# A change to a kernel

A Trainium2 kernel in Tile for eight cores. Each change is traced through the code before it is run; then its result is given, and at the end why.

## The inputs

From the reference program:

~~~python
D_MODEL = 1024
BATCH = 1
SEQ = 512
DEPTH = 2
GRID_W = 64
CTX_LEN = 256
ROPE_DIM = 64
ROPE_BASE = 10000.0
EPS = 1e-6
HG_HEADS = 4
HG_DIM = 128
HG_W = HG_HEADS * HG_DIM
MLA_HEADS = 4
MLA_NOPE = 128
MLA_ROPE = ROPE_DIM
MLA_V = 128
MLA_Q_RANK = 384
MLA_KV_RANK = 256
DA_HEADS = 4
DA_DIM = ROPE_DIM
DA_V = 2 * DA_DIM
RT_HEADS = 4
RT_K = ROPE_DIM
RT_V = 128
MLP_HIDDEN = 4 * D_MODEL
CHUNK = 64
Q_BLOCK = 128
ADA_STD = 0.5
N_EVEN = (DEPTH + 1) // 2
N_ODD = DEPTH // 2
A_SPLITS = (HG_W, HG_W, HG_W, HG_W, HG_W, MLA_Q_RANK, MLA_KV_RANK, MLA_ROPE)
C_SPLITS = (DA_HEADS * 2 * DA_DIM, DA_HEADS * 2 * DA_DIM, DA_HEADS * DA_V,
            RT_HEADS * RT_K, RT_HEADS * RT_K, RT_HEADS * RT_V, RT_HEADS * RT_V)
A_IN = sum(A_SPLITS)
C_IN = sum(C_SPLITS)
MIX_W = HG_W + MLA_HEADS * MLA_V
kernel_name = "hybrid_hgrn2_mla_diffattn_retnet_dit"
~~~

The reference program's inputs, by name, type and shape, before any split over the cores:

~~~text
x: bfloat16 [1, 512, 1024]
c: bfloat16 [1, 1024]
ctx: bfloat16 [1, 256, 1024]
c_ctx: bfloat16 [1024]
ada_w: bfloat16 [2, 1024, 6144]
ada_b: bfloat16 [2, 6144]
norm_w: bfloat16 [2, 2, 1024]
w_o: bfloat16 [2, 1024, 1024]
mlp_w1: bfloat16 [2, 1024, 4096]
mlp_w2: bfloat16 [2, 4096, 1024]
a_w_in: bfloat16 [1, 1024, 3264]
hg_lb: bfloat16 [1, 2, 512]
hg_norm: bfloat16 [1, 128]
mla_q_norm: bfloat16 [1, 384]
mla_kv_norm: bfloat16 [1, 256]
mla_w_uq: bfloat16 [1, 384, 768]
mla_w_ukv: bfloat16 [1, 256, 1024]
mla_qk_q: bfloat16 [1, 192]
mla_qk_k: bfloat16 [1, 192]
c_w_in: bfloat16 [1, 1024, 3072]
da_lambda: bfloat16 [1, 4, 64]
da_qk_q: bfloat16 [1, 64]
da_qk_k: bfloat16 [1, 64]
da_subln: bfloat16 [1, 128]
rt_decay: bfloat16 [1, 2, 4]
rt_norm: bfloat16 [1, 128]
~~~

## The kernel

This version passes the check below. Parts that the changes do not touch are left out, as marked.

~~~python
import math
import numpy as np
import ml_dtypes
import concourse.bass as bass
from concourse import mybir
BF = mybir.dt.bfloat16
F32 = mybir.dt.float32
F16 = mybir.dt.float16
ACT = mybir.ActivationFunctionType
ALU = mybir.AluOpType
AX = mybir.AxisListType
ALL = ("core_a", "core_b", "hbm")
GROUPS = [list(range(8))]
EPS = 1e-6
NAT = [0, 1, 2, 4, 3, 5]
def input_shard_spec():
    return {
        "norm_w": (None, None, ALL),
        "w_o": (None, None, ALL),
        "mlp_w1": (None, None, ALL),
        "mlp_w2": (None, ALL, None),
    }
def _tables():
    t = np.arange(128)
    lv = [64, 32, 16, 8, 4, 2, 1]
    M = np.zeros((128, 8, 128), np.float32)
    K = np.zeros((128, 8, 128), np.float32)
# ... lines 28 to 36 left out
    TK = (t[:, None] > t[None]).astype(np.float32)
    TK = np.concatenate([TK, np.ones((128, 1), np.float32), np.zeros((128, 7), np.float32)], 1)
# ... lines 39 to 51 left out
    sgn = np.tile(np.repeat([-1.0, 1.0], 16), 2).astype(np.float32)
# ... lines 53 to 68 left out
def kernel(tc, ins, outs):
    nc = tc.nc
    V, S, PE, G, SP = nc.vector, nc.scalar, nc.tensor, nc.gpsimd, nc.sync
# ... lines 72 to 78 left out
    t_idf = nc.inline_tensor(np.eye(128).astype(np.float32), name="idf")
# ... lines 80 to 84 left out
    h_v, d_v = ps_v // 2, ps_v % 2
    from contextlib import ExitStack
    with ExitStack() as es:
# ... lines 88 to 92 left out
        def T(shape, dt, name, tag=None):
            return sb.tile(shape, dt, name=name, tag=tag or name)
        def M(shape, dt, name, tag=None):
            return cur[0].tile(shape, dt, name=name, tag=tag or name)
        def X(shape, dt, tag, bufs=None):
            return cur[1].tile(shape, dt, name=tag, tag=tag, **({"bufs": bufs} if bufs else {}))
        def W(shape, dt, tag, bufs=None):
            return wk.tile(shape, dt, name=tag, tag=tag, **({"bufs": bufs} if bufs else {}))
        def PA(dt=F32):
            return psa.tile([128, 512 if dt == F32 else 1024], dt, name="pa", tag="pa")
        def PB(dt=F32):
            return psb.tile([128, 1024 if dt == F32 else 2048], dt, name="pb", tag="pb")
# ... lines 105 to 111 left out
        idf = T([128, 128], F32, "idf_s")
# ... lines 113 to 116 left out
        def load_ada(l, s, eng):
            pp = ps_sp if eng is SP else ps_act
            eng.dma_start(out=ada[l][s], in_=ins["ada_w"][l].rearrange("(k p) n -> p k n", p=128)[:, :, bass.ds(pp * 128 + s * 1024, 128)])
        xr = [T([128, 2, 1024], BF, f"xr{p}", f"R4{p}") for p in range(3)]
        xin = ins["x"][0].rearrange("(a b p) f -> b p a f", b=2, p=128)
        S.dma_start(out=rows[0:8, :], in_=ins["c"][0].rearrange("(k p) -> k p", p=128))
        S.dma_start(out=rows[8:16, :], in_=ins["c_ctx"][:].rearrange("(k p) -> k p", p=128))
        S.dma_start(out=idb[:], in_=t_idb[:])
        S.dma_start(out=rows[16:20, :], in_=ins["norm_w"][:].rearrange("a b f -> (a b) f"))
        load_ada(0, 1, SP)
        load_ada(0, 0, SP)
        SP.dma_start(out=rows[20:32, :], in_=ins["ada_b"][:].rearrange("l (s f) -> (l s) f", f=1024)[:, bass.ds(ps_sp * 128, 128)])
        SP.dma_start(out=xr[0][:], in_=ins["ctx"][0].rearrange("(c p) f -> p c f", p=128))
        SP.dma_start(out=xr[1][:], in_=xin[0])
        SP.dma_start(out=xr[2][:], in_=xin[1])
# ... lines 132 to 134 left out
        SP.dma_start(out=idf[:], in_=t_idf[:])
        def in_weights(src):
            for dst, off in ((w_lat[:], lat_off), (w_hg[:, :, 0:128], 512 + d_sp * 512 + h_sp * 128),
                             (w_hg[:, :, 128:256], 1536 + h_sp * 128), (w_hg[:, :, 256:384], h_sp * 128), (w_hg[:, :, 384:512], 2048 + h_sp * 128)):
                V.tensor_copy(dst[:, 0, 0:1], src)
                SP.dma_start(out=dst, in_=awin[:, :, bass.ds(off, 128)])
# ... lines 141 to 166 left out
        def load_layer0():
            wos[0], w1s[0] = T([128, 8, 128], BF, "wo0"), T([128, 8, 512], BF, "w1_0")
            for t, name in ((wos, "w_o"), (w1s, "mlp_w1")):
                SP.dma_start(out=t[0][:], in_=ins[name][0].rearrange("(k p) n -> p k n", p=128))
# ... lines 171 to 173 left out
        w_ckv = T([128, 8, 448], BF, "w_ckv", "wa")
        w_cq = T([128, 8, 192], BF, "w_cq", "wc")
        w_cg = T([128, 8, 128], BF, "w_cg", "wb")
# ... lines 177 to 190 left out
        def table_loads(src):
            for t in (gr[:, 0, 0:1], gr[:, 1, 0:1], lamr[:, 0, 0:1], decr[:, 0:1], distt_s[:, 0:1]):
                V.tensor_copy(t, src)
            SP.dma_start(out=gr[:, 0, :], in_=ins["da_qk_q"][0].partition_broadcast(128))
            SP.dma_start(out=gr[:, 1, :], in_=ins["da_qk_k"][0].partition_broadcast(128))
            SP.dma_start(out=distt_s[:], in_=t_dist[bass.ds(d_sp, 1)].rearrange("a p f -> p (a f)"))
            SP.dma_start(out=lamr[:].rearrange("p a b -> p (a b)"), in_=ins["da_lambda"][0].rearrange("a b -> (a b)").partition_broadcast(128))
            SP.dma_start(out=decr[:], in_=ins["rt_decay"][0][:, bass.ds(h_sp, 1)].rearrange("a b -> (a b)").partition_broadcast(128))
# ... lines 199 to 205 left out
        def rstd(o, i, n):
            S.activation(o, i, ACT.Ln, bias=epsc[:], scale=1.0 / n)
            S.activation(o, o, ACT.Exp, scale=-0.5)
        def times_sigmoid(o, x, n):
            e = W([128, n], F32, "silu_e")
            S.activation(e[:], x, ACT.Exp, scale=-1.0)
            S.activation(e[:], e[:], ACT.Ln, bias=1.0)
            S.activation(e[:], e[:], ACT.Exp, scale=-1.0)
            V.tensor_tensor(o, x, e[:], ALU.mult)
        def silu(o, src, n):
            t = W([128, n], F32, "silu_t")
            V.tensor_scalar(t[:], src, -80.0, None, ALU.max)
            times_sigmoid(o, t[:], n)
        group = {}
        def open_group(bufs, n):
            group["cm"] = tc.collective(replica_groups=GROUPS, shared_outs=bufs, sems=n)
            group["cc"] = group["cm"].__enter__()
            group["i"] = 0
            group["open"] = []
        def arrive(dst):
            for e in list(group["open"]):
                if e[0] is dst:
                    e[1].wait_inc(e[2], e[3], acquire=[dst[:]], expected_ns=e[4])
                    group["open"].remove(e)
        def close_group():
            for e in list(group["open"]):
                arrive(e[0])
            group["cm"].__exit__(None, None, None)
        def bcast_all(tile, src, pat, rearr=False):
            cc, dst = group["cc"], tile[:]
            r = cc.sems[group["i"]]
            group["i"] += 1
            kw = {"rearrange": pat} if rearr else {"repeat": pat}
            inc = cc.remote_dma_broadcast_einops(dst, src, remote_sem=r, **kw)
            n = 1
            for d in dst.shape:
                n *= d
            group["open"].append((tile, cc, r, inc, 1500 + n * 2 // 330))
        def ag(dst, src):
            n = len(src.shape) - 1
            ax = " ".join("abcd"[:n])
            bcast_all(dst, src, f"R p {ax} -> S p R {ax}")
        def a2a(dst, src):
            n = len(src.shape) - 2
            ax = " ".join("abcd"[:n])
            bcast_all(dst, src, f"R p S {ax} -> S p R {ax}", rearr=True)
# ... lines 252 to 257 left out
        sub_s = T([128, 1], F32, "sub_s")
        cols2 = T([128, 32], F32, "cols2")
        lam_init = 0.8 - 0.6 * math.exp(-0.3 * 1)
        mod = [T([128, 6, 2], F32, f"mod{l}") for l in range(2)]
        amul = [T([128, 2, 2], F32, f"amul{l}") for l in range(2)]
        def mod_raw(l, ss):
            pm = PA()
            for s in ss:
                for k in range(8):
                    PE.matmul(pm[:, 2 * s:2 * s + 2], lhsT=ada[l][s][:, k, :], rhs=scT[:].rearrange("p (v k) -> p k v", v=2)[:, k, :], start=k == 0, stop=k == 7)
            a, b = ss[0], ss[-1] + 1
            V.tensor_tensor(mod[l][:, a:b, :], pm[:, 2 * a:2 * b].rearrange("p (s v) -> p s v", v=2),
                            cols[:, 20 + 6 * l + a:20 + 6 * l + b].unsqueeze(2).to_broadcast([128, b - a, 2]), ALU.add)
        def mod_derive(l, ss):
            if 5 in ss:
                V.tensor_scalar(g2x[l][:], mod[l][:, 5, :], 16.0, None, ALU.mult)
            for i in range(2):
                if 3 * i + 1 in ss:
                    V.tensor_scalar(amul[l][:, i, :], mod[l][:, 3 * i + 1, :], 1.0, cols[:, 16 + 2 * l + i:17 + 2 * l + i], ALU.add, ALU.mult)
        def modulation(l, ss):
            mod_raw(l, ss)
            mod_derive(l, ss)
        def load_ada1():
            t = T([128, 8, 4, 128], BF, "ada1b", "w2_0")
            ada[1] = [T([128, 8, 128], BF, f"ada1_{i}", f"adas{i}")[:] for i in range(2)] + [t[:, :, i] for i in range(4)]
            for s in range(6):
                load_ada(1, s, SP)
# ... lines 285 to 288 left out
        mods = T([128, 4], F32, "mods")
        V.tensor_copy(mods[:, 0:2], amul[0][:, 0, :])
        V.tensor_copy(mods[:, 2:4], mod[0][:, 0, :])
        ag(modg, mods[:])
        close_group()
        sh16 = T([128, 8, 2], F16, "sh16")
        in_weights(mods[:, 0:1])
        second_loads()
        def lanes(gens, width):
            gens, active = list(gens), []
            while gens or active:
                while gens and len(active) < width:
                    active.append(gens.pop(0))
                for g in list(active):
                    try:
                        next(g)
                    except StopIteration:
                        active.remove(g)
        xo = [T([128, 256], F32, f"xo{p}") for p in range(3)]
        xT = [T([128, 8, 256], BF, f"xT{p}", f"R3{p}") for p in range(3)]
        XH = [T([128, 8, 256], F16, f"XH{p}", f"R1{p}") for p in range(3)]
        rs0 = M([128, 6], F32, "rs0")
        Rb = M([128, 768], F32, "Rb")
        for p in range(3):
# ... lines 313 to 315 left out
            for hf in range(2):
# ... lines 317 to 320 left out
                V.tensor_copy(xT[p][:, 4 * hf:4 * hf + 4, :].rearrange("p a b -> p (a b)"), px[:])
            V.tensor_copy(xo[p][:], xT[p][:, bass.ds(ps_v, 1), :].rearrange("p a b -> p (a b)"))
        rstd(rs0[:], rs0[:], 1024)
        for p in range(3):
            pR = PA()
            for c in range(2):
                PE.matmul(pR[:, c * 128:c * 128 + 128], lhsT=rs0[:, 2 * p + c:2 * p + c + 1].to_broadcast([128, 128]), rhs=idf[:], start=True, stop=True)
            S.copy(Rb[:, p * 256:p * 256 + 256], pR[:, 0:256])
        whl = [W([128, 2, 8, 128], F16, "w2s") for v in range(2)]
        def lat_weights(v):
            for k in range(8):
                S.activation(whl[v][:, 0, k, :], w_lat[:, k, :], ACT.Copy, scale=modg[:, k, v:v + 1])
                V.scalar_tensor_tensor(whl[v][:, 1, k, :], w_lat[:, k, :], modg[:, k, v:v + 1], whl[v][:, 0, k, :], ALU.mult, ALU.subtract)
        def scale_x(p):
            v = 1 if p == 0 else 0
            for k in range(8):
                if k % 4 == 3:
                    S.activation(XH[p][:, k, :], xT[p][:, k, :], ACT.Copy, scale=modg[:, k, v:v + 1])
                else:
                    V.tensor_scalar(XH[p][:, k, :], xT[p][:, k, :], modg[:, k, v:v + 1], None, ALU.mult)
        V.tensor_copy(sh16[:], modg[:, :, 2:4])
# ... lines 342 to 344 left out
        def shift_zv():
            for v in range(2):
                pb = PA()
                for k in range(8):
                    PE.matmul(pb[:, 0:256], lhsT=sh16[:, k, v:v + 1].to_broadcast([128, 128]), rhs=w_hg[:, k, 0:256], start=k == 0, stop=k == 7)
                S.copy(bzv[:, v, :], pb[:, 0:256])
        bcol = M([128, 3, 2], F32, "bcol")
        def shift_col(i, ws):
            pb = PA()
            for k in range(8):
                PE.matmul(pb[:, 0:2], lhsT=ws[:, k, :], rhs=sh16[:, k, :], start=k == 0, stop=k == 7)
            V.tensor_copy(bcol[:, i, :], pb[:, 0:2])
        shift_col(0, w_lat[:])
        pr2 = PA(BF)
        PE.transpose(pr2[:, 0:32], rows2[:], idb[0:32, 0:32])
        V.tensor_copy(cols2[:], pr2[:, 0:32])
        V.tensor_scalar(sub_s[:], cols2[:, 7:8], 1.0 - lam_init, None, ALU.mult)
        latg = M([128, 1], F32, "latg")
        V.tensor_copy(latg[:], cols2[:, bass.ds(lat_gi, 1)])
        blg = M([128, 2], F32, "blg")
        V.tensor_scalar(blg[:], bcol[:, 0, :], latg[:], None, ALU.mult)
        def silu_b(o, src, R, i, v, n):
            t = W([128, n], F32, "silu_t")
            V.tensor_tensor(t[:], src, R, ALU.mult)
            V.tensor_scalar(t[:], t[:], bcol[:, i, v:v + 1], -80.0, ALU.add, ALU.max)
            yield
            times_sigmoid(o, t[:], n)
        def stat_start(xoa, sgt):
            sq = W([128, 256], BF, "nsq", 2)
            S.activation(sq[:], xoa, ACT.Square)
            pq = PA()
            for c in range(2):
                PE.matmul(pq[:, c:c + 1], lhsT=sq[:, c * 128:c * 128 + 128], rhs=ones_c[:], start=True, stop=True)
            ss = W([128, 2], F32, "nss", 3)
            V.tensor_copy(ss[:], pq[:, 0:2])
            ag(sgt, ss[:])
        def stat_end(sgt):
            arrive(sgt)
            tot = W([128, 2], F32, "ntot", 3)
            V.tensor_reduce(tot[:], sgt[:].rearrange("p r c -> p c r"), AX.X, ALU.add)
            rstd(tot[:], tot[:], 1024)
            pR = PA()
            for c in range(2):
                PE.matmul(pR[:, c * 128:c * 128 + 128], lhsT=tot[:, c:c + 1].to_broadcast([128, 128]), rhs=idf[:], start=True, stop=True)
            return pR
        def scale_send(xoa, l, i, p, hdst):
            v = 1 if p == 0 else 0
            hm = W([128, 256], F16, "nhm", 2)
            V.tensor_scalar(hm[:], xoa, amul[l][:, i, v:v + 1], None, ALU.mult)
            ag(hdst, hm[:])
        def norm_send(pR, xoa, l, i, p, hdst):
            v = 1 if p == 0 else 0
            xn = W([128, 256], F32, "nxn", 3)
            V.tensor_tensor(xn[:], pR[:, 0:256], xoa, ALU.mult)
            hm = W([128, 256], F16, "nhm", 2)
            V.tensor_scalar(hm[:], xn[:], amul[l][:, i, v:v + 1], mod[l][:, 3 * i, v:v + 1], ALU.mult, ALU.add)
            ag(hdst, hm[:])
        def rope_tab(dst_c, dst_s, cc, ssn, g, ns):
            V.tensor_tensor(dst_c, cc, g.unsqueeze(1).to_broadcast([128, ns, 64]), ALU.mult)
            gs = g.rearrange("p (a b c) -> p a b c", a=2, b=2)
            for b in range(2):
                for a in range(2):
                    o = a * 32 + b * 16
                    V.tensor_tensor(dst_s[:, :, o:o + 16], ssn[:, :, o:o + 16],
                                    gs[:, a, 1 - b, :].unsqueeze(1).to_broadcast([128, ns, 16]), ALU.mult)
        ropo = T([128, 2, 3, 64], F32, "ropo")
        mk_c = M([128, 6, 64], F32, "mk_c"); mk_s = M([128, 6, 64], F32, "mk_s")
        mq_c = M([128, 3, 64], F32, "mq_c"); mq_s = M([128, 3, 64], F32, "mq_s")
        def rope_tables():
            for p in range(3):
                V.tensor_copy(ropo[:, :, p, :], rope[:, :, bass.ds(d_v + 2 * p, 1), :].rearrange("p a b c -> p a (b c)"))
            rope_tab(mk_c[:], mk_s[:], rope[:, 0], rope[:, 1], gn[:, 1, 128:192], 6)
            rope_tab(mq_c[:], mq_s[:], ropo[:, 0], ropo[:, 1], gn[:, 0, 128:192], 3)
        LH = [T([128, 8, 256], F16, f"LH{p}", f"R4{p}") for p in range(3)]
        LL = [T([128, 8, 256], F16, f"LL{p}", f"R2{p}") for p in range(3)]
        LSQ = [M([128, 8, 2], F32, f"LSQ{p}") for p in range(3)]
        orx = [M([128, 8, 128], F16, f"orx{p}") for p in range(3)]
        open_group([t[:] for t in LH + LL + LSQ + orx], 12)
        qT = M([128, 768], F16, "hqT")
        kT = M([128, 768], F16, "hkT")
# ... lines 425 to 428 left out
        def lat_lane(p):
            v = 1 if p == 0 else 0
            pl = PA()
            for i in range(2):
# ... lines 433 to 436 left out
            yield
            sq = W([128, 256], BF, "nsq", 2)
            S.activation(sq[:], t[:], ACT.Square, bias=bcol[:, 0, v:v + 1])
            lm = X([128, 2, 256], F16, "kk")
            S.activation(lm[:, 0, :], t[:], ACT.Identity, scale=latg[:], bias=blg[:, v:v + 1])
            V.tensor_scalar(t[:], t[:], latg[:], blg[:, v:v + 1], ALU.mult, ALU.add)
            ag(LH[p], lm[:, 0, :])
            yield
            V.tensor_tensor(lm[:, 1, :], t[:], lm[:, 0, :], ALU.subtract)
            ag(LL[p], lm[:, 1, :])
            pq = PA()
            for c in range(2):
                PE.matmul(pq[:, c:c + 1], lhsT=sq[:, c * 128:c * 128 + 128], rhs=ones_c[:], start=True, stop=True)
            lsqm = X([128, 2], F32, "lsqm")
            V.tensor_copy(lsqm[:], pq[:, 0:2])
            ag(LSQ[p], lsqm[:])
        def hgp_lane(p):
            v = 1 if p == 0 else 0
            zt = X([128, 2, 128], F32, "kvs")
            for c in range(2):
# ... lines 457 to 459 left out
                r = rs0[:, 2 * p + c:2 * p + c + 1]
                V.scalar_tensor_tensor(zt[:, c, :], pz[:, 0:128], r, bzv[:, v, 0:128], ALU.mult, ALU.add)
                V.scalar_tensor_tensor(vN[:, 2 * p + c, :], pz[:, 128:256], r, bzv[:, v, 128:256], ALU.mult, ALU.add)
            yield
            z = zt[:]
            sl = slice(2 * p, 2 * p + 2)
            az = W([128, 2, 128], F32, "silu_e")
            S.activation(az[:], z, ACT.Abs)
            S.activation(az[:], az[:], ACT.Exp, scale=-1.0)
            S.activation(az[:], az[:], ACT.Ln, bias=1.0)
            gg = X([128, 2, 128], F32, "kkf")
            V.scalar_tensor_tensor(gg[:], z, 0.0, az[:], ALU.min, ALU.subtract)
            yield
            V.tensor_scalar(gN[:, sl, :], gg[:], -60000.0, None, ALU.max)
            V.tensor_tensor(gg[:], gg[:], z, ALU.subtract)
            S.activation(kN[:, sl, :], gg[:], ACT.Exp)
            yield
            pk = PA(F16)
            for c in range(2):
                PE.transpose(pk[:, c * 128:c * 128 + 128], kN[:, 2 * p + c, :], idh[:])
            S.copy(kT[:, p * 256:p * 256 + 256], pk[:, 0:256])
        def hgq_lane(p):
            v = 1 if p == 0 else 0
            pq = PA()
            for k in range(8):
                PE.matmul(pq[:, 0:256], lhsT=w_hg[:, k, 256:384], rhs=XH[p][:, k, :], start=k == 0, stop=k == 7)
            yield from silu_b(qT[:, p * 256:p * 256 + 256], pq[:, 0:256], Rb[:, p * 256:p * 256 + 256], 1, v, 256)
        def gate_lane(p):
            v = 1 if p == 0 else 0
            pg = PA()
            for k in range(8):
                PE.matmul(pg[:, 0:256], lhsT=w_hg[:, k, 384:512], rhs=XH[p][:, k, :], start=k == 0, stop=k == 7)
            yield from silu_b(gT[:, p, :], pg[:, 0:256], Rb[:, p * 256:p * 256 + 256], 2, v, 256)
        KV = M([128, 6, 128], F32, "KV")
        DEC = M([128, 6], F32, "DEC")
        QH = M([128, 6, 128], F16, "QH")
# ... lines 496 to 533 left out
        SIN = M([128, 6, 128], F16, "SIN")
        state = [None]
        def hg_states(i0, i1):
# ... lines 537 to 539 left out
            A_ = [0, 1, 2, 4, 3, 5]
            B_ = [1, 0, 5, 3, 4, 2]
# ... lines 542 to 549 left out
        YG = [None] * 3
        Y = [T([128, 2, 128], F16, f"Y{p}") for p in range(3)]
# ... lines 552 to 566 left out
        def hg_out(p):
# ... lines 568 to 576 left out
            R = X([128, 128], F32, "oR")
# ... lines 578 to 580 left out
            V.tensor_tensor(Y[p][:, 0, :], of[:], gT[:, p, bass.ds(d_v * 128, 128)], ALU.mult)
        def rope_apply(dst, x, tc_, ts_, n, w, tag):
            t2 = X([128, n, w], F32, tag + "2")
            V.tensor_tensor(dst, x, tc_, ALU.mult)
            xs = x.rearrange("p n (a b c) -> p n a b c", b=2, c=16)
            t2s = t2[:].rearrange("p n (a b c) -> p n a b c", b=2, c=16)
            tss = ts_.rearrange("p n (a b c) -> p n a b c", b=2, c=16)
            for b in range(2):
                V.tensor_tensor(t2s[:, :, :, b, :], xs[:, :, :, 1 - b, :], tss[:, :, :, b, :], ALU.mult)
            V.tensor_tensor(dst, dst, t2[:], ALU.add)
        LT = M([128, 6, 2], F32, "LT")
# ... lines 592 to 597 left out
        def rstd_q():
            q6 = X([128, 3, 2], F32, "q6", 1)
            for p in range(3):
                V.tensor_reduce(q6[:, p, :], LSQ[p][:, 0:3, :].rearrange("p r c -> p c r"), AX.X, ALU.add)
            V.tensor_copy(LTo[:].unsqueeze(2), q6[:, :, bass.ds(d_v, 1)])
            rstd(LTo[:], LTo[:], 384)
# ... lines 604 to 659 left out
        def mq_lane():
# ... lines 661 to 665 left out
            for p in range(3):
                LO = X([128, 2, 3, 128], F16, "LO", 1)
# ... lines 668 to 703 left out
        def softmax(ps, n, scale):
            m = X([128, 1], F32, "smm", 4)
            V.tensor_reduce(m[:], ps[:, 0:n], AX.X, ALU.max)
            V.tensor_scalar(m[:], m[:], -scale, None, ALU.mult)
            P = X([128, 768], F16, "qd", smbufs[0])
            r = X([128, 1], F32, "smr", 4)
            S.activation(P[:, 0:n], ps[:, 0:n], ACT.Exp, bias=m[:], scale=scale, accum_out=r[:])
            V.reciprocal(r[:], r[:])
            return P, r
        def pv(po, P, ns, vt):
            pt = PA(F16)
            for s in range(ns):
                PE.transpose(pt[:, s * 128:s * 128 + 128], P[:, s * 128:s * 128 + 128], idh[:])
            PT = W([128, 768], F16, "w2s")
            V.tensor_copy(PT[:, 0:ns * 128], pt[:, 0:ns * 128])
            for s in range(ns):
                PE.matmul(po, lhsT=vt[:, s, :], rhs=PT[:, s * 128:s * 128 + 128], start=s == 0, stop=s == ns - 1)
# ... lines 721 to 737 left out
        lanes([lat_lane(p) for p in range(3)], 2)
# ... lines 739 to 744 left out
        lanes([f(p) for p in range(3) for f in (hgp_lane, hgq_lane, gate_lane)], 3)
        rope_tables()
        def mod_lane():
            modulation(0, [2, 3, 4, 5])
            load_ada1()
            yield
        lanes([hgc_lane(0), hgc_lane(1), mk_lane(0)], 3)
        lanes([hgc_lane(2), mq_lane(), mk_lane(1), mod_lane()], 3)
        late_loads(KV[:, 2, 0:1])
        hg_states(0, 6)
        def send_lane():
            for p in range(3):
                hg_send(p)
                yield
        lanes([send_lane(), mk_lane(2)], 2)
        modulation(1, [0, 1, 2, 3, 4, 5])
        w2s_[0] = T([128, 4, 1024], BF, "w2_0")
        SP.dma_start(out=w2s_[0][:], in_=ins["mlp_w2"][0].rearrange("(k p) n -> p k n", p=128))
        lanes([att_lane(p) for p in range(3)], 3)
        close_group()
        YG = [T([128, 8, 2, 128], F16, f"YG{p}", f"R1{p}") for p in range(3)]
        Hm = [T([128, 8, 256], F16, f"Hm{p}", f"R2{p}") for p in range(3)]
        RV = [T([128, 8, 256], F16, f"RV{p}", f"R3{p}") for p in range(3)]
        H1 = [T([128, 8, 256], F16, f"H1{p}", f"R4{p}") for p in range(3)]
        nsg = [T([128, 8, 2], F32, f"nsg{i}") for i in range(6)]
        shg = T([128, 8, 8], F16, "shg")
        open_group([t[:] for t in YG + Hm + RV + H1 + nsg + [shg]], 19)
        def y_lane(p):
            yield from hg_out(p)
            ag(YG[p], Y[p][:])
        lanes([y_lane(p) for p in range(3)], 3)
        shm = T([128, 8], F16, "shm")
        V.memset(shm[:], 0.0)
        for i, (l, j) in enumerate(((0, 3), (1, 0), (1, 3))):
            V.tensor_copy(shm[:, 2 * i:2 * i + 2], mod[l][:, j, :])
        ag(shg, shm[:])
        mx.close()
        mbias = [T([128, 4, 2], F32, f"mbias{l}") for l in range(2)]
        def mlp_bias(l):
            pb = PA()
            for mt in range(4):
                for k in range(8):
                    PE.matmul(pb[:, 2 * mt:2 * mt + 2], lhsT=w1s[l][:, k, mt * 128:mt * 128 + 128], rhs=shg[:, k, 4 * l:4 * l + 2], start=k == 0, stop=k == 7)
            S.activation(mbias[l][:].rearrange("p a b -> p (a b)"), pb[:, 0:8], ACT.Copy, scale=0.25)
        def proj_mlp(l, p, yg, H2, rv, sgt):
            wo, w1, w2 = wos, w1s, w2s_
            v = 1 if p == 0 else 0
            arrive(yg)
            po = PA()
            yv = yg[:].rearrange("p (h f) w t -> p h f w t", f=2)
            for k in range(8):
                PE.matmul(po[:, 0:256], lhsT=wo[l][:, k, :], rhs=yv[:, k % 4, :, k // 4, :], start=k == 0, stop=k == 7)
            V.scalar_tensor_tensor(xo[p][:], po[:, 0:256], mod[l][:, 2, v:v + 1], xo[p][:], ALU.mult, ALU.add)
            scale_send(xo[p][:], l, 1, p, H2)
            stat_start(xo[p][:], sgt)
            yield
            pR = stat_end(sgt)
            Rt = W([128, 256], F32, "nxn", 3)
            S.copy(Rt[:], pR[:, 0:256])
            arrive(H2)
            hid = W([128, 4, 256], F16, "hid")
            for m in range(2):
                ph = PA()
                for mm in range(2):
                    mt = 2 * m + mm
                    for k in range(8):
                        PE.matmul(ph[:, mm * 256:mm * 256 + 256], lhsT=w1[l][:, k, mt * 128:mt * 128 + 128], rhs=H2[:, k, :], start=k == 0, stop=k == 7)
                hn = X([128, 2, 256], F32, "hn")
                V.tensor_tensor(hn[:], ph[:].rearrange("p (a b) -> p a b", a=2), Rt[:].unsqueeze(1).to_broadcast([128, 2, 256]), ALU.mult)
                rl = W([128, 512], F16, "rl")
                for mm in range(2):
                    S.activation(rl[:, mm * 256:mm * 256 + 256], hn[:, mm, :], ACT.Relu, scale=0.25, bias=mbias[l][:, 2 * m + mm, v:v + 1])
                V.tensor_tensor(hid[:, 2 * m:2 * m + 2, :].rearrange("p a b -> p (a b)"), rl[:], rl[:], ALU.mult)
            if l == 0:
                if p == 0:
                    table_loads(hid[:, 0, 0:1])
                load_next(p, hid)
            yield
            src = W([128, 8, 256], F16, "w2s")
            for f in range(4):
                pf = PA()
                for ff in range(2):
                    ft = 2 * f + ff
                    for k in range(4):
                        PE.matmul(pf[:, ff * 256:ff * 256 + 256], lhsT=w2[l][:, k, ft * 128:ft * 128 + 128], rhs=hid[:, k, :], start=k == 0, stop=k == 3)
                dst = src[:, 2 * f:2 * f + 2, :].rearrange("p a b -> p (a b)")
                if f % 2:
                    S.copy(dst, pf[:])
                else:
                    V.tensor_copy(dst, pf[:])
            a2a(rv, src[:])
            yield
            arrive(rv)
            pr_ = PA()
            for r in range(8):
                PE.matmul(pr_[:, 0:256], lhsT=idh[:], rhs=rv[:, r, :], start=r == 0, stop=r == 7)
            V.scalar_tensor_tensor(xo[p][:], pr_[:, 0:256], g2x[l][:, v:v + 1], xo[p][:], ALU.mult, ALU.add)
        def layer0_tail(p):
            yield from proj_mlp(0, p, YG[p], Hm[p], RV[p], nsg[p])
            stat_start(xo[p][:], nsg[3 + p])
            yield
            norm_send(stat_end(nsg[3 + p]), xo[p][:], 1, 0, p, H1[p])
        mx = ExitStack()
        smbufs[0] = 4
        cur[0] = mx.enter_context(tc.sbuf_pool(name="m1", bufs=1))
        cur[1] = mx.enter_context(tc.sbuf_pool(name="x1", bufs=2))
        wos[1], w1s[1], w2s_[1] = M([128, 8, 128], BF, "wo1"), M([128, 8, 512], BF, "w1_1"), M([128, 4, 1024], BF, "w2_1")
        def load_next(p, src):
            t, name = ((wos, "w_o"), (w1s, "mlp_w1"), (w2s_, "mlp_w2"))[p]
            V.tensor_copy(t[1][:, 0, 0:1], src[:, 0, 0:1])
            SP.dma_start(out=t[1][:], in_=ins[name][1].rearrange("(k p) n -> p k n", p=128))
        def interleave(gens, order):
            for i in order:
                next(gens[i], None)
        tails = [layer0_tail(p) for p in range(3)]
        interleave(tails, [0, 1, 2])
        arrive(shg)
        mlp_bias(0)
        interleave(tails, [0, 1, 0, 1, 2, 0, 2, 1, 0, 2, 1, 2])
        close_group()
        ck_c = M([128, 6, 192], F32, "ck_c"); ck_s = M([128, 6, 192], F32, "ck_s")
        cq_c = M([128, 2, 192], F32, "cq_c"); cq_s = M([128, 2, 192], F32, "cq_s")
        rope_tab(ck_c[:, :, 0:64], ck_s[:, :, 0:64], rope[:, 0], rope[:, 1], gr[:, 1, :], 6)
        V.tensor_copy(ck_c[:, :, 64:128], ck_c[:, :, 0:64])
        V.tensor_copy(ck_s[:, :, 64:128], ck_s[:, :, 0:64])
        V.tensor_scalar(ck_c[:, :, 128:192], rope[:, 0], 0.125, None, ALU.mult)
        V.tensor_scalar(ck_s[:, :, 128:192], rope[:, 1], 0.125, None, ALU.mult)
        rope_tab(cq_c[:, :, 0:64], cq_s[:, :, 0:64], ropo[:, 0, 1:3], ropo[:, 1, 1:3], gr[:, 0, :], 2)
        V.tensor_copy(cq_c[:, :, 64:128], cq_c[:, :, 0:64])
        V.tensor_copy(cq_s[:, :, 64:128], cq_s[:, :, 0:64])
        V.tensor_copy(cq_c[:, :, 128:192], ropo[:, 0, 1:3])
        V.tensor_copy(cq_s[:, :, 128:192], ropo[:, 1, 1:3])
        lp = M([128, 2, 64], F32, "lp")
        lamv = M([128, 2], F32, "lamv")
        V.tensor_tensor(lp[:], lamr[:].rearrange("p (a b) c -> p a b c", b=2)[:, :, 0, :], lamr[:].rearrange("p (a b) c -> p a b c", b=2)[:, :, 1, :], ALU.mult)
        V.tensor_reduce(lamv[:], lp[:], AX.X, ALU.add)
        S.activation(lamv[:], lamv[:], ACT.Exp)
        nlam = M([128, 1], F32, "nlam")
# ... lines 883 to 886 left out
        S.activation(l1[:], decr[:], ACT.Abs)
        S.activation(l1[:], l1[:], ACT.Exp, scale=-1.0)
        S.activation(l1[:], l1[:], ACT.Ln, bias=1.0)
        V.scalar_tensor_tensor(lg[:], decr[:], 0.0, l1[:], ALU.min, ALU.subtract)
        DT = M([128, 6, 256], F16, "DT")
# ... lines 892 to 896 left out
        for s in range(6):
            e1 = W([128, 256], F32, "silu_e")
            e2 = W([128, 256], F32, "silu_t")
            if s < 2:
                S.activation(e1[:], dv_[:, s, :], ACT.Exp, scale=lg[:, 0:1])
                S.activation(e2[:], dv_[:, s, :], ACT.Exp, scale=nlg[:], bias=c768[:])
            else:
                for e, sg, op, col in ((e1, 1.0, ALU.is_ge, 0), (e2, -1.0, ALU.is_le, 1)):
                    t0 = W([128, 256], F32, "nxn", 3)
                    V.tensor_scalar(t0[:], dv_[:, s, :], sg, 0.0, ALU.mult, ALU.max)
                    S.activation(t0[:], t0[:], ACT.Exp, scale=lg[:, col:col + 1])
                    V.scalar_tensor_tensor(e[:], dv_[:, s, :], 0.0, t0[:], op, ALU.mult)
            V.tensor_tensor(DT[:, s, :], e1[:], e2[:], ALU.add)
        dkT = M([128, 768], F16, "dkT")
        rkT = M([64, 768], F16, "rkT")
        cV = M([128, 6, 256], F16, "cV")
        dqT = M([128, 2, 128], F16, "dqT")
        rqT = M([64, 2, 128], F16, "rqT")
        rg = M([128, 2, 128], F32, "rg")
        Ho = M([128, 8, 2, 128], F16, "Ho")
        def qk_side(x, n, tc_, ts_, dstT, dstR, tag):
            sq = X([128, n, 128], F32, tag + "sq")
            S.activation(sq[:], x[:, :, 0:128], ACT.Square)
            rs = X([128, n, 3], F32, tag + "rs")
            V.memset(rs[:], 1.0)
            V.tensor_reduce(rs[:, :, 0:2], sq[:].rearrange("p n (a b) -> p n a b", a=2), AX.X, ALU.add)
            rstd(rs[:, :, 0:2], rs[:, :, 0:2], 64)
            t = X([128, n, 192], F32, tag + "t")
            rope_apply(t[:], x, tc_, ts_, n, 192, tag + "r")
            kk = X([128, n, 192], F16, tag + "kk")
            V.tensor_tensor(kk[:].rearrange("p n (a b) -> p n a b", a=3), t[:].rearrange("p n (a b) -> p n a b", a=3),
                            rs[:].unsqueeze(3).to_broadcast([128, n, 3, 64]), ALU.mult)
            pt = PA(F16)
            for c in range(n):
                PE.transpose(pt[:, c * 128:c * 128 + 128], kk[:, c, 0:128], idh[:])
                PE.transpose(pt[0:64, 256 + c * 128:384 + c * 128], kk[:, c, 128:192], idh[:])
            S.copy(dstT, pt[:, 0:n * 128])
            V.tensor_copy(dstR, pt[0:64, 256:256 + n * 128])
        for p in range(3):
            arrive(H1[p])
            pk = PB()
            for c in range(2):
                for k in range(8):
                    PE.matmul(pk[:, c * 512:c * 512 + 448], lhsT=H1[p][:, k, c * 128:c * 128 + 128], rhs=w_ckv[:, k, :], start=k == 0, stop=k == 7)
            kv = pk[:].rearrange("p (c n) -> p c n", c=2)
            S.copy(cV[:, 2 * p:2 * p + 2, :], kv[:, :, 192:448])
            qk_side(kv[:, :, 0:192], 2, ck_c[:, 2 * p:2 * p + 2, :], ck_s[:, 2 * p:2 * p + 2, :],
                    dkT[:, p * 256:p * 256 + 256], rkT[:, p * 256:p * 256 + 256], "ck")
            if p:
                V.tensor_copy(Ho[:, :, p - 1, :], H1[p][:, :, bass.ds(d_v * 128, 128)])
                pq = PA()
                for k in range(8):
                    PE.matmul(pq[:, 0:192], lhsT=Ho[:, k, p - 1, :], rhs=w_cq[:, k, :], start=k == 0, stop=k == 7)
                qk_side(pq[:, 0:192].unsqueeze(1), 1, cq_c[:, p - 1:p, :], cq_s[:, p - 1:p, :], dqT[:, p - 1, :], rqT[:, p - 1, :], "cq")
        pg = PA()
        for k in range(8):
            PE.matmul(pg[:, 0:256], lhsT=w_cg[:, k, :], rhs=Ho[:, k].rearrange("p a b -> p (a b)"), start=k == 0, stop=k == 7)
        silu(rg[:].rearrange("p a b -> p (a b)"), pg[:, 0:256], 256)
        Y1 = [M([128, 2, 128], F16, f"Y1{q}") for q in range(2)]
        YH = [T([128, 8, 2, 128], F16, f"YH{q}", f"R1{q}") for q in range(2)]
        Hm1 = [T([128, 8, 256], F16, f"Hn{q}", f"R2{q}") for q in range(2)]
        RV1 = [T([128, 8, 256], F16, f"RW{q}", f"R3{q}") for q in range(2)]
        fg = [T([128, 8, 2, 128], BF, f"fg{q}", f"R4{q}") for q in range(2)]
        nsg1 = [T([128, 8, 2], F32, f"nsh{i}") for i in range(2)]
        open_group([t[:] for t in YH + Hm1 + RV1 + fg + nsg1], 10)
        AR = M([128, 6, 256], F16, "AR")
        for s2 in range(3):
            pr_ = PA()
            for c in range(2):
                s = 2 * s2 + c
                PE.matmul(pr_[:, c * 256:c * 256 + 256], lhsT=rkT[:, s * 128:s * 128 + 128], rhs=rqT[:].rearrange("p a b -> p (a b)"), start=True, stop=True)
            V.tensor_tensor(AR[:, 2 * s2:2 * s2 + 2, :].rearrange("p a b -> p (a b)"), pr_[:], DT[:, 2 * s2:2 * s2 + 2, :].rearrange("p a b -> p (a b)"), ALU.mult)
        pro = PA()
        for s in range(6):
            PE.matmul(pro[:, 0:256], lhsT=cV[:, s, 128:256], rhs=AR[:, s, :], start=s == 0, stop=s == 5)
        def head_norm(dst, src, n, gcol, gate, tag):
            sq = X([128, n], BF, tag + "q")
            S.activation(sq[:], src, ACT.Square)
            pn = PA()
            PE.matmul(pn[:, 0:n], lhsT=ones_m[:], rhs=sq[:], start=True, stop=True)
            R = X([128, n], F32, tag + "R")
            rstd(R[:], pn[:, 0:n], 128)
            if gate is not None:
                V.tensor_tensor(R[:], R[:], gate, ALU.mult)
            V.scalar_tensor_tensor(dst, src, gcol, R[:], ALU.mult, ALU.mult)
        yr = M([128, 256], F16, "yr")
        head_norm(yr[:], pro[:, 0:256], 256, cols2[:, 8:9], rg[:].rearrange("p a b -> p (a b)"), "rn")
        for q in range(2):
            Ps = []
            for c in range(2):
                ps = PB()
                for a, b in ((0, 512), (512, 768)):
                    PE.matmul(ps[:, a:b], lhsT=dqT[64 * c:64 * c + 64, q, :], rhs=dkT[64 * c:64 * c + 64, a:b], start=True, stop=True)
                Ps.append(softmax(ps, 768, 0.125))
            (P0, r0), (P1, r1) = Ps
            V.tensor_tensor(r1[:], r1[:], nlam[:], ALU.mult)
            V.tensor_scalar(P0[:], P0[:], r0[:], None, ALU.mult)
            V.scalar_tensor_tensor(P0[:], P1[:], r1[:], P0[:], ALU.mult, ALU.add)
            po = PA()
            pv(po[:, 0:128], P0, 6, cV[:, :, 0:128])
            head_norm(Y1[q][:, 0, :], po[:, 0:128], 128, sub_s[:], None, "dn")
            V.tensor_copy(Y1[q][:, 1, :], yr[:, q * 128:q * 128 + 128])
            ag(YH[q], Y1[q][:])
        mlp_bias(1)
        def layer1_tail(q):
            p = q + 1
            yield from proj_mlp(1, p, YH[q], Hm1[q], RV1[q], nsg1[q])
            xb = W([128, 256], F16, "xb")
            V.tensor_copy(xb[:], xo[p][:])
            pt = PA(F16)
            for c in range(2):
                PE.transpose(pt[:, c * 128:c * 128 + 128], xb[:, c * 128:c * 128 + 128], idh[:])
            xt = W([128, 2, 128], BF, "xt")
            V.tensor_copy(xt[:].rearrange("p a b -> p (a b)"), pt[:, 0:256])
            ag(fg[q], xt[:])
            yield
            arrive(fg[q])
            for c in range(2):
                r0 = (2 * c + q) * 128
                (SP if c else S).dma_start(out=out[0, r0:r0 + 128, :].rearrange("t (r f) -> t r f", r=8), in_=fg[q][:, :, c, :])
        interleave([layer1_tail(q) for q in range(2)], [0, 1] * 6)
        close_group()
        mx.close()
~~~

## The check

Each version is built for the chip and then run in the instruction-level simulator with its race detector on. The run must end, and the outputs must be finite and agree with the reference within bounds. A version can fail by a data race, a semaphore race, a deadlock, NaN or inf, wrong values, a read of memory that it has not written, or a refusal by the build. The simulator fills memory that was never written with NaN and refuses most reads of bytes that still belong to an earlier tile. Tile gives a tile its slot at its first write; tiles of one tag take their slots in the order in which the code first writes them, while other ready work may be reordered; a deadlock over slots is found when the kernel is built. The race detector takes semaphore waits and drains, with what follows from them, as order. Queue order serves between TensorE's matmuls and transposes, except in the row-tile case below; on another engine it does not order a compute instruction's write after an earlier compute instruction's read, whatever the distance. It also counts as data races, when nothing orders them, two engines on one PSUM bank and 32-partition quadrant, reads included; two matmuls from different row tiles of one tiling mode into one bank and quadrant; and two Pool instructions in which different Q7 cores both read or both write the same 16 partitions, the cores being counted from each operand's start partition. A wait on an engine's compute instruction covers its earlier compute instructions. Most reads of SBUF or PSUM bytes last written under another tensor's name are refused, padding included.

## Change 1, to the kernel above

~~~diff
--- before.py
+++ after.py
@@ -378,11 +378,13 @@
             ss = W([128, 2], F32, "nss", 3)
             V.tensor_copy(ss[:], pq[:, 0:2])
             ag(sgt, ss[:])
-        def stat_end(sgt):
+        def stat_tok(sgt, tot):
             arrive(sgt)
-            tot = W([128, 2], F32, "ntot", 3)
             V.tensor_reduce(tot[:], sgt[:].rearrange("p r c -> p c r"), AX.X, ALU.add)
             rstd(tot[:], tot[:], 1024)
+        def stat_end(sgt):
+            tot = W([128, 2], F32, "ntot", 3)
+            stat_tok(sgt, tot)
             pR = PA()
             for c in range(2):
                 PE.matmul(pR[:, c * 128:c * 128 + 128], lhsT=tot[:, c:c + 1].to_broadcast([128, 128]), rhs=idf[:], start=True, stop=True)
@@ -391,13 +393,6 @@
             v = 1 if p == 0 else 0
             hm = W([128, 256], F16, "nhm", 2)
             V.tensor_scalar(hm[:], xoa, amul[l][:, i, v:v + 1], None, ALU.mult)
-            ag(hdst, hm[:])
-        def norm_send(pR, xoa, l, i, p, hdst):
-            v = 1 if p == 0 else 0
-            xn = W([128, 256], F32, "nxn", 3)
-            V.tensor_tensor(xn[:], pR[:, 0:256], xoa, ALU.mult)
-            hm = W([128, 256], F16, "nhm", 2)
-            V.tensor_scalar(hm[:], xn[:], amul[l][:, i, v:v + 1], mod[l][:, 3 * i, v:v + 1], ALU.mult, ALU.add)
             ag(hdst, hm[:])
         def rope_tab(dst_c, dst_s, cc, ssn, g, ns):
             V.tensor_tensor(dst_c, cc, g.unsqueeze(1).to_broadcast([128, ns, 64]), ALU.mult)
@@ -841,9 +836,8 @@
             V.scalar_tensor_tensor(xo[p][:], pr_[:, 0:256], g2x[l][:, v:v + 1], xo[p][:], ALU.mult, ALU.add)
         def layer0_tail(p):
             yield from proj_mlp(0, p, YG[p], Hm[p], RV[p], nsg[p])
+            scale_send(xo[p][:], 1, 0, p, H1[p])
             stat_start(xo[p][:], nsg[3 + p])
-            yield
-            norm_send(stat_end(nsg[3 + p]), xo[p][:], 1, 0, p, H1[p])
         mx = ExitStack()
         smbufs[0] = 4
         cur[0] = mx.enter_context(tc.sbuf_pool(name="m1", bufs=1))
@@ -860,8 +854,7 @@
         interleave(tails, [0, 1, 2])
         arrive(shg)
         mlp_bias(0)
-        interleave(tails, [0, 1, 0, 1, 2, 0, 2, 1, 0, 2, 1, 2])
-        close_group()
+        interleave(tails, [0, 1, 0, 1, 2, 0, 2, 1, 2])
         ck_c = M([128, 6, 192], F32, "ck_c"); ck_s = M([128, 6, 192], F32, "ck_s")
         cq_c = M([128, 2, 192], F32, "cq_c"); cq_s = M([128, 2, 192], F32, "cq_s")
         rope_tab(ck_c[:, :, 0:64], ck_s[:, :, 0:64], rope[:, 0], rope[:, 1], gr[:, 1, :], 6)
@@ -914,89 +907,153 @@
         rqT = M([64, 2, 128], F16, "rqT")
         rg = M([128, 2, 128], F32, "rg")
         Ho = M([128, 8, 2, 128], F16, "Ho")
+        bk = M([128, 2, 448], F32, "bk")
+        bq = M([128, 192], F32, "bq")
+        bg = M([128, 1], F32, "bg")
+        for v in (1, 0):
+            pb = PA()
+            for k in range(8):
+                PE.matmul(pb[:, 0:448], lhsT=shg[:, k, 2 + v:3 + v].to_broadcast([128, 128]), rhs=w_ckv[:, k, :], start=k == 0, stop=k == 7)
+            S.copy(bk[:, v, :], pb[:, 0:448])
+        pb = PA()
+        for k in range(8):
+            PE.matmul(pb[:, 0:192], lhsT=shg[:, k, 2:3].to_broadcast([128, 128]), rhs=w_cq[:, k, :], start=k == 0, stop=k == 7)
+        for k in range(8):
+            PE.matmul(pb[:, 256:257], lhsT=w_cg[:, k, :], rhs=shg[:, k, 2:3], start=k == 0, stop=k == 7)
+        S.copy(bq[:], pb[:, 0:192])
+        S.copy(bg[:], pb[:, 256:257])
         def qk_side(x, n, tc_, ts_, dstT, dstR, tag):
             sq = X([128, n, 128], F32, tag + "sq")
             S.activation(sq[:], x[:, :, 0:128], ACT.Square)
+            t = X([128, n, 192], F32, tag + "t")
+            if ts_ is None:
+                V.tensor_tensor(t[:], x, tc_, ALU.mult)
+            else:
+                rope_apply(t[:], x, tc_, ts_, n, 192, tag + "r")
             rs = X([128, n, 3], F32, tag + "rs")
             V.memset(rs[:], 1.0)
             V.tensor_reduce(rs[:, :, 0:2], sq[:].rearrange("p n (a b) -> p n a b", a=2), AX.X, ALU.add)
             rstd(rs[:, :, 0:2], rs[:, :, 0:2], 64)
-            t = X([128, n, 192], F32, tag + "t")
-            rope_apply(t[:], x, tc_, ts_, n, 192, tag + "r")
+            yield
             kk = X([128, n, 192], F16, tag + "kk")
             V.tensor_tensor(kk[:].rearrange("p n (a b) -> p n a b", a=3), t[:].rearrange("p n (a b) -> p n a b", a=3),
                             rs[:].unsqueeze(3).to_broadcast([128, n, 3, 64]), ALU.mult)
+            yield
             pt = PA(F16)
             for c in range(n):
                 PE.transpose(pt[:, c * 128:c * 128 + 128], kk[:, c, 0:128], idh[:])
                 PE.transpose(pt[0:64, 256 + c * 128:384 + c * 128], kk[:, c, 128:192], idh[:])
             S.copy(dstT, pt[:, 0:n * 128])
-            V.tensor_copy(dstR, pt[0:64, 256:256 + n * 128])
-        for p in range(3):
+            S.copy(dstR, pt[0:64, 256:256 + n * 128])
+        tok = [M([128, 2], F32, f"tok{p}") for p in range(3)]
+        tokq = M([128, 2], F32, "tokq")
+        def kv_lane(p):
+            v = 1 if p == 0 else 0
             arrive(H1[p])
             pk = PB()
             for c in range(2):
                 for k in range(8):
                     PE.matmul(pk[:, c * 512:c * 512 + 448], lhsT=H1[p][:, k, c * 128:c * 128 + 128], rhs=w_ckv[:, k, :], start=k == 0, stop=k == 7)
-            kv = pk[:].rearrange("p (c n) -> p c n", c=2)
-            S.copy(cV[:, 2 * p:2 * p + 2, :], kv[:, :, 192:448])
-            qk_side(kv[:, :, 0:192], 2, ck_c[:, 2 * p:2 * p + 2, :], ck_s[:, 2 * p:2 * p + 2, :],
-                    dkT[:, p * 256:p * 256 + 256], rkT[:, p * 256:p * 256 + 256], "ck")
+            stat_tok(nsg[3 + p], tok[p])
+            yield
+            kvn = X([128, 2, 192], F32, "kvn")
+            for c in range(2):
+                r = tok[p][:, c:c + 1]
+                V.scalar_tensor_tensor(kvn[:, c, :], pk[:, c * 512:c * 512 + 192], r, bk[:, v, 0:192], ALU.mult, ALU.add)
+                V.scalar_tensor_tensor(cV[:, 2 * p + c, :], pk[:, c * 512 + 192:c * 512 + 448], r, bk[:, v, 192:448], ALU.mult, ALU.add)
             if p:
                 V.tensor_copy(Ho[:, :, p - 1, :], H1[p][:, :, bass.ds(d_v * 128, 128)])
-                pq = PA()
+                V.tensor_copy(tokq[:, p - 1:p], tok[p][:, bass.ds(d_v, 1)])
+            yield
+            yield from qk_side(kvn[:], 2, ck_c[:, 2 * p:2 * p + 2, :], ck_s[:, 2 * p:2 * p + 2, :] if p else None,
+                               dkT[:, p * 256:p * 256 + 256], rkT[:, p * 256:p * 256 + 256], "ck")
+        def q_lane():
+            yield
+            yield
+            pq = PA()
+            for q in range(2):
                 for k in range(8):
-                    PE.matmul(pq[:, 0:192], lhsT=Ho[:, k, p - 1, :], rhs=w_cq[:, k, :], start=k == 0, stop=k == 7)
-                qk_side(pq[:, 0:192].unsqueeze(1), 1, cq_c[:, p - 1:p, :], cq_s[:, p - 1:p, :], dqT[:, p - 1, :], rqT[:, p - 1, :], "cq")
-        pg = PA()
-        for k in range(8):
-            PE.matmul(pg[:, 0:256], lhsT=w_cg[:, k, :], rhs=Ho[:, k].rearrange("p a b -> p (a b)"), start=k == 0, stop=k == 7)
-        silu(rg[:].rearrange("p a b -> p (a b)"), pg[:, 0:256], 256)
+                    PE.matmul(pq[:, q * 192:q * 192 + 192], lhsT=Ho[:, k, q, :], rhs=w_cq[:, k, :], start=k == 0, stop=k == 7)
+            qn = X([128, 2, 192], F32, "kvn")
+            for q in range(2):
+                V.scalar_tensor_tensor(qn[:, q, :], pq[:, q * 192:q * 192 + 192], tokq[:, q:q + 1], bq[:], ALU.mult, ALU.add)
+            yield
+            yield from qk_side(qn[:], 2, cq_c[:], cq_s[:], dqT[:].rearrange("p a b -> p (a b)"), rqT[:].rearrange("p a b -> p (a b)"), "ck")
+        def gate1_lane():
+            pg = PA()
+            for k in range(8):
+                PE.matmul(pg[:, 0:256], lhsT=w_cg[:, k, :], rhs=Ho[:, k].rearrange("p a b -> p (a b)"), start=k == 0, stop=k == 7)
+            for q in range(2):
+                PE.matmul(pg[:, 256 + q * 128:384 + q * 128], lhsT=tokq[:, q:q + 1].to_broadcast([128, 128]), rhs=idf[:], start=True, stop=True)
+            Rq = W([128, 256], F32, "nxn", 3)
+            S.copy(Rq[:], pg[:, 256:512])
+            yield
+            t = W([128, 256], F32, "silu_t")
+            V.tensor_tensor(t[:], pg[:, 0:256], Rq[:], ALU.mult)
+            V.tensor_scalar(t[:], t[:], bg[:], -80.0, ALU.add, ALU.max)
+            yield
+            times_sigmoid(rg[:].rearrange("p a b -> p (a b)"), t[:], 256)
+        lanes([kv_lane(0), kv_lane(1), kv_lane(2), q_lane()], 2)
+        close_group()
         Y1 = [M([128, 2, 128], F16, f"Y1{q}") for q in range(2)]
         YH = [T([128, 8, 2, 128], F16, f"YH{q}", f"R1{q}") for q in range(2)]
         Hm1 = [T([128, 8, 256], F16, f"Hn{q}", f"R2{q}") for q in range(2)]
         RV1 = [T([128, 8, 256], F16, f"RW{q}", f"R3{q}") for q in range(2)]
-        fg = [T([128, 8, 2, 128], BF, f"fg{q}", f"R4{q}") for q in range(2)]
+        fg = [[T([128, 8, 128], BF, f"fg{q}{c}", ("R40", "R41", "R42", "R12")[2 * q + c]) for c in range(2)] for q in range(2)]
         nsg1 = [T([128, 8, 2], F32, f"nsh{i}") for i in range(2)]
-        open_group([t[:] for t in YH + Hm1 + RV1 + fg + nsg1], 10)
-        AR = M([128, 6, 256], F16, "AR")
-        for s2 in range(3):
-            pr_ = PA()
-            for c in range(2):
-                s = 2 * s2 + c
-                PE.matmul(pr_[:, c * 256:c * 256 + 256], lhsT=rkT[:, s * 128:s * 128 + 128], rhs=rqT[:].rearrange("p a b -> p (a b)"), start=True, stop=True)
-            V.tensor_tensor(AR[:, 2 * s2:2 * s2 + 2, :].rearrange("p a b -> p (a b)"), pr_[:], DT[:, 2 * s2:2 * s2 + 2, :].rearrange("p a b -> p (a b)"), ALU.mult)
-        pro = PA()
-        for s in range(6):
-            PE.matmul(pro[:, 0:256], lhsT=cV[:, s, 128:256], rhs=AR[:, s, :], start=s == 0, stop=s == 5)
+        open_group([t[:] for t in YH + Hm1 + RV1 + fg[0] + fg[1] + nsg1], 12)
         def head_norm(dst, src, n, gcol, gate, tag):
-            sq = X([128, n], BF, tag + "q")
+            sq = X([128, n], BF, tag + "q", 1 if gate is not None else 2)
             S.activation(sq[:], src, ACT.Square)
+            yield
             pn = PA()
             PE.matmul(pn[:, 0:n], lhsT=ones_m[:], rhs=sq[:], start=True, stop=True)
-            R = X([128, n], F32, tag + "R")
+            R = X([128, n], F32, tag + "R", 1 if gate is not None else 2)
             rstd(R[:], pn[:, 0:n], 128)
+            yield
             if gate is not None:
                 V.tensor_tensor(R[:], R[:], gate, ALU.mult)
             V.scalar_tensor_tensor(dst, src, gcol, R[:], ALU.mult, ALU.mult)
-        yr = M([128, 256], F16, "yr")
-        head_norm(yr[:], pro[:, 0:256], 256, cols2[:, 8:9], rg[:].rearrange("p a b -> p (a b)"), "rn")
-        for q in range(2):
+        def ret_lane():
+            AR = M([128, 6, 256], F16, "AR")
+            for s2 in range(3):
+                pr_ = PA()
+                for c in range(2):
+                    s = 2 * s2 + c
+                    PE.matmul(pr_[:, c * 256:c * 256 + 256], lhsT=rkT[:, s * 128:s * 128 + 128], rhs=rqT[:].rearrange("p a b -> p (a b)"), start=True, stop=True)
+                V.tensor_tensor(AR[:, 2 * s2:2 * s2 + 2, :].rearrange("p a b -> p (a b)"), pr_[:], DT[:, 2 * s2:2 * s2 + 2, :].rearrange("p a b -> p (a b)"), ALU.mult)
+                yield
+            pro = PA()
+            for s in range(6):
+                PE.matmul(pro[:, 0:256], lhsT=cV[:, s, 128:256], rhs=AR[:, s, :], start=s == 0, stop=s == 5)
+            osb = M([128, 256], F32, "osb")
+            S.copy(osb[:], pro[:, 0:256])
+            yield
+            yr = M([128, 2, 128], F16, "yr")
+            yield from head_norm(yr[:].rearrange("p a b -> p (a b)"), osb[:], 256, cols2[:, 8:9], rg[:].rearrange("p a b -> p (a b)"), "rn")
+            for q in range(2):
+                V.tensor_copy(Y1[q][:, 1, :], yr[:, q, :])
+        def da_lane(q):
             Ps = []
             for c in range(2):
                 ps = PB()
                 for a, b in ((0, 512), (512, 768)):
                     PE.matmul(ps[:, a:b], lhsT=dqT[64 * c:64 * c + 64, q, :], rhs=dkT[64 * c:64 * c + 64, a:b], start=True, stop=True)
                 Ps.append(softmax(ps, 768, 0.125))
+                yield
             (P0, r0), (P1, r1) = Ps
             V.tensor_tensor(r1[:], r1[:], nlam[:], ALU.mult)
-            V.tensor_scalar(P0[:], P0[:], r0[:], None, ALU.mult)
+            S.activation(P0[:], P0[:], ACT.Copy, scale=r0[:])
             V.scalar_tensor_tensor(P0[:], P1[:], r1[:], P0[:], ALU.mult, ALU.add)
+            yield
             po = PA()
             pv(po[:, 0:128], P0, 6, cV[:, :, 0:128])
-            head_norm(Y1[q][:, 0, :], po[:, 0:128], 128, sub_s[:], None, "dn")
-            V.tensor_copy(Y1[q][:, 1, :], yr[:, q * 128:q * 128 + 128])
+            osb = X([128, 128], F32, "dosb")
+            S.copy(osb[:], po[:, 0:128])
+            yield
+            yield from head_norm(Y1[q][:, 0, :], osb[:], 128, sub_s[:], None, "dn")
             ag(YH[q], Y1[q][:])
+        lanes([ret_lane(), da_lane(0), gate1_lane(), da_lane(1)], 4)
         mlp_bias(1)
         def layer1_tail(q):
             p = q + 1
@@ -1008,12 +1065,13 @@
                 PE.transpose(pt[:, c * 128:c * 128 + 128], xb[:, c * 128:c * 128 + 128], idh[:])
             xt = W([128, 2, 128], BF, "xt")
             V.tensor_copy(xt[:].rearrange("p a b -> p (a b)"), pt[:, 0:256])
-            ag(fg[q], xt[:])
-            yield
-            arrive(fg[q])
-            for c in range(2):
+            for c in range(2):
+                ag(fg[q][c], xt[:, c, :])
+            yield
+            for c in range(2):
+                arrive(fg[q][c])
                 r0 = (2 * c + q) * 128
-                (SP if c else S).dma_start(out=out[0, r0:r0 + 128, :].rearrange("t (r f) -> t r f", r=8), in_=fg[q][:, :, c, :])
+                (SP if c else S).dma_start(out=out[0, r0:r0 + 128, :], in_=fg[q][c][:].rearrange("p r f -> p (r f)"))
         interleave([layer1_tail(q) for q in range(2)], [0, 1] * 6)
         close_group()
         mx.close()
~~~

### Trace

1. Hunks in order.
- `stat_end` is split into `stat_tok(sgt, tot)` (arrive, reduce, `rstd`) and a remainder that keeps `ntot` and the `pR` matmuls.
- `norm_send` goes.
- `layer0_tail` sends `xo*amul` to `H1[p]`, then the sums to `nsg[3+p]`, with one yield fewer.
- The `interleave` list has nine entries, and `close_group()` moves down.
- New `bk`, `bq`, `bg` come from `shg` columns 2 and 3.
- `qk_side` becomes a generator with an optional `ts_`; `kv_lane`, `q_lane`, `gate1_lane` use `tok`, `tokq`, tag `kvn`.
- `fg` becomes four tiles on R40, R41, R42, R12; the group takes 12 semaphores.
- `head_norm`, `ret_lane`, `da_lane` become lanes.
- The final sends and stores go by `fg[q][c]`.

2. Do the tails finish? `proj_mlp` yields three times, so each tail needs four resumes. `interleave(tails, [0, 1, 2])` gives one each, and `[0, 1, 0, 1, 2, 0, 2, 1, 2]` gives three each. The fourth resume runs the `xo` update, `scale_send`, `stat_start`. Tail 0 ends at entry 6, tail 1 at entry 8, tail 2 at entry 9, so every `H1` and `nsg[3+p]` send is issued before the lanes that arrive on it.

3. Semaphore counts. The first group holds 3+3+3+3 tiles, six `nsg` and `shg`: 19, each sent once (`nsg[0..2]` in `proj_mlp`, `nsg[3..5]` in the tail end). The second holds YH 2, Hm1 2, RV1 2, fg 4, nsg1 2: 12, matching `open_group(..., 12)`. `arrive` matches with `e[0] is dst`, and each `fg[q][c]` is a separate tile. The waits of the removed `stat_end(nsg[3 + p])` now sit in `stat_tok(nsg[3 + p], tok[p])` before `close_group()`.

4. Is the algebra the same? Formerly h = x·r·amul + shift, then h@W. Now `H1` holds x·amul, the product is multiplied by `tok` per token, and shift@W is added. `shm[:, 2 * i:2 * i + 2]` with i=1 is `mod[1][:, 0, :]`, so columns 2 and 3 are the layer-1 shift for v=0 and v=1. `bk[:, v, :]` uses `2 + v`, and `kv_lane` takes v=1 for p=0; `bq` and `bg` use column 2, right for image tokens. Tokens lie on partitions for kv and q, hence the `to_broadcast` rows; features lie on partitions for the gate, hence the column `bg`. The gate needs r along the free axis: `tokq[:, q]` broadcast against `idf` gives row r[t] on all partitions, like `pR`. The formulas agree.

5. Are the bias operands legal and written? `shg` arrived before `mlp_bias(0)`; `w_ckv`, `w_cq`, `w_cg` are loaded in left-out lines and were read about here before. F16 `lhsT` broadcast against a BF weight has the form of `shift_zv`. In `pb` the 192-column group ends before the start at column 256 clears its bits. The Trainium skill (PSUM) says that such a clear leaves data alone, so the finished columns 0..191 survive. `pg` is likewise: columns 0..255 are complete before the two starts at 256 and 384.

6. Lane schedule, width 2. Rounds 1–5 run kv0 and kv1: matmul and `tok`; `kvn`; first part of `qk_side`; `kk`; transposes. Round 6 starts kv2 and q. In round 7 kv2 writes `Ho[:, :, 1, :]` and `tokq[:, 1:2]` while q makes its second empty yield. In round 8 q reads both `Ho` halves and both `tokq` columns, a round after kv2's writes, so all are written first in program order, and Tile tracks the dependency. The `Ho` columns `d_v * 128` and the `tok` column `d_v` name the same token chunk.

7. Could two live `pk` tiles lock up? The PB slot count is left out. With one slot, pk1 would wait for the reads of pk0; those need `tok[0]`, which comes from `nsg[3]` with no later TensorE work. There is no cycle. `kvn`, with two slots, is read one round after writing by at most two lanes. `ckt`, `ckrs` and `ckkk` have the same two-lane lifetime.

8. `qk_side` operands. x is now SBUF `[128, 2, 192]`; q passes `cq_c[:]` of that shape. Its destinations flatten to 256 columns, matching n=2. The transposes fill columns 0..255 and, on 64 partitions, 256..511 of a 1024-column F16 tile. ScalarE reads PSUM legally for `dstR`. `scalar_tensor_tensor` has one PSUM tensor, one SBUF tensor and a `[128, 1]` scalar, all from partition 0.

9. Does `ts_` None for p=0 lose a term? It drops the sine part for chunks 0 and 1, equal only if `rope[:, 1, 0:2]` is zero. The table is in left-out lines. The branch keeps the cosine and gain, consistent with unrotated context tokens, but the printed lines do not prove it; this remains a value risk.

10. Is `Y1` complete when sent? Width 4, order ret, da0, gate, da1. ret: rounds 1–3 AR, 4 `osb`, 5 square, 6 `rstd`, 7 final product and both copies into `Y1[q][:, 1, :]`. da: rounds 1–2 softmax, 3 mix, 4 `pv`, 5 square, 6 `rstd`, 7 product and `ag(YH[q], Y1[q][:])`. Both reach round 7, where ret is ahead in `active`, so its copies precede both sends in program order. gate1 writes `rg` in round 3, before ret reads it in round 7. The order is tight but holds.

11. Slots in these lanes. Each da holds two P and two `smr`: four, against `smbufs[0] = 4` and 4. `dnq` and `dnR` have two for two lanes; `rnq` and `rnR` have one for one user. `pg` is held one round; `pro` and `po` are copied out at once into `osb` and `dosb`. Every PB score tile is consumed by `softmax` in its own resume. Row tiles 0 and 64 write different PB tiles; a reused slot first waits for the softmax reads, which followed the earlier matmuls.

12. In-place `S.activation(P0[:], P0[:], ACT.Copy, scale=r0[:])` is an SBUF F16 operation with an fp32 pointer scale, and its dependencies cross engines through Tile. `r0` and `r1` are separate tiles.

13. `fg` slots: R40, R41, R42 belonged to `H1[0..2]`, last read in kv lanes before `close_group()`; R12 belonged to `YG[2]`, read in layer 0. All are created after that close. A fg tile needs 2048 bytes in a slot that held 4096. The store `"p r f -> p (r f)"` yields `[128, 1024]` for `out[0, r0:r0 + 128, :]` in the earlier feature order.

14. Space: M gains about 5.5 KiB (`bk` 3584, `osb` 1024, `bq` 768, small ones); X loses the `cq` tags (about 4.9 KiB) and 1.5 KiB of `rn` slots, and gains 4 KiB. Net growth is near 3 KiB; the total cannot be formed from the printed lines.

15. Weighing: no fault follows from the printed lines. The riskiest new access is the send of `Y1[q]`, closed by `lanes([ret_lane(), da_lane(0), gate1_lane(), da_lane(1)], 4)`, which resumes ret first in round 7. The residues are the context sine table and space. The forecast is a pass.

Verdict before the run: it passes the check (chance of passing: 83 in 100).

### Result

The version passed the check.

## Why change 1 passed

A near version read memory that it had not written, or went out of bounds:

~~~text
concourse.bass_interp.WorkerFailure: Worker process crashed during simulation: 1 (exit code 1), 2 (exit code 1), 4 (exit code 1), 5 (exit code 1), 6 (exit code 1), 7 (exit code 1), 8 (exit code 1)
Worker 1 raised RuntimeError: Attempt to read data for sbuf tensor Ho_2243 (id: 342) accessed memory that's potentially conflicting with
- mkR_462 (line 96, id: 106)
(The other workers' errors are in this exception's `raised`, and on stderr.)
~~~

From that version to this one:

~~~diff
--- before.py
+++ after.py
@@ -969,4 +969,6 @@
                                dkT[:, p * 256:p * 256 + 256], rkT[:, p * 256:p * 256 + 256], "ck")
         def q_lane():
+            yield
+            yield
             pq = PA()
             for q in range(2):
~~~

The easiest place to break is the order in which `q_lane` reads `Ho` after `kv_lane(2)` fills its second half. `lanes(..., 2)` runs `kv_lane(0)` and `kv_lane(1)` through rounds 1 to 5, so `kv_lane(2)` and `q_lane` both start in round 6. `kv_lane(2)` writes `Ho[:, :, 1, :]` and `tokq[:, 1:2]` only on its second resume, round 7. The two bare `yield` lines of `q_lane` pass rounds 6 and 7, so its matmuls with `lhsT=Ho[:, k, q, :]` are issued in round 8, after both halves exist. Tile then turns that program order into a dependency.

The near version lacks just those two lines. There `q_lane` issues its reads in round 6. Half 0 was written by `kv_lane(1)`, half 1 by nobody, so its bytes were still those of an earlier tile. The message names that pair, `Ho_2243` and `mkR_462`; that half 1 is the part read is likely, since the message gives no index. The deciding rule, that most reads of bytes last written under another tensor's name are refused, comes from the stated check and shows in the message. By the printed order a single `yield` would also suffice, since `kv_lane(2)` precedes `q_lane` in `active` (not run).

On a chip. No chip run of this version is shown, and a pass in the simulator leaves that open.

The trace in hindsight. The forecast was right. Step 6 decided it: its round count puts the `Ho` write in round 7 and the read in round 8, and the near run shows the refusal when the read is issued before that write. The last step instead ranked the send of `Y1[q]` as riskiest; that order also holds, with ret ahead of both da lanes in round 7. Step 14 is inexact: with slots padded to 32 bytes, "about 5.5 KiB" is 5536 bytes, 5.41 KiB, and the `cq` tags are 4928 bytes, 4.81 KiB rather than "about 4.9 KiB"; the net, 3168 bytes, still fits "near 3 KiB". Steps 5, 7, 9 and 14 touched left-out lines. The pass settles space and slots, and the dropped context sine within the check's bounds.

To carry over. When straight-line code becomes generators run by a round-robin, count resumes to find the round in which each half of a shared tile is written, and check that every reader's round comes later, or the same round behind the writer.
